# A change to a kernel

A Trainium2 kernel in raw Bass. Each change is traced through the code before it is run; then its result is given, and at the end why.

## The inputs

From the reference program:

~~~python
D_MODEL = 1024
BATCH = 1
SEQ = 512
DEPTH = 1
PLE_DIM = 256
NSA_HEADS = 8
NSA_KV_GROUPS = 2
NSA_REP = NSA_HEADS // NSA_KV_GROUPS
NSA_HEAD_DIM = 64
NSA_WIDTH = NSA_HEADS * NSA_HEAD_DIM
CMP_BLOCK = 32
CMP_STRIDE = 16
SEL_BLOCK = 64
N_SEL = 16
WINDOW = 512
SEL_Q_CHUNK = 16
MLA_HEADS = 8
Q_LORA = 256
KV_LORA = 128
QK_NOPE = 64
QK_ROPE = 32
V_DIM = 64
MLA_WIDTH = MLA_HEADS * V_DIM
ROPE_THETA = 10000.0
MAX_POS_OFFSET = 4096
D_FF = 2816
CONV_WIDTH = 3
Q_BLOCK = 128
EPS = 1e-6
NEG = -1e30
BIG = 1e9
IN_SIZES = (NSA_WIDTH, 6 * NSA_KV_GROUPS * NSA_HEAD_DIM, 3 * NSA_HEADS, Q_LORA, KV_LORA, QK_ROPE, 2 * D_MODEL)
N_IN = NSA_WIDTH + 6 * NSA_KV_GROUPS * NSA_HEAD_DIM + 3 * NSA_HEADS + Q_LORA + KV_LORA + QK_ROPE + 2 * D_MODEL
DEPTH_2 = 2
CHUNK = 64
N_A = DEPTH_2 // 2
N_B = DEPTH_2 - N_A
HGRN_EXPAND = 128
HGRN_HEADS = D_MODEL // 128
HGRN_FDIM = HGRN_HEADS * HGRN_EXPAND
HGRN_VDIM = D_MODEL // HGRN_HEADS
DIFF_HEADS = D_MODEL // 128
REL_BUCKETS = 32
def setup_inputs(seed=0):
    out = dict(first_inputs(seed))
    for name, value in second_inputs(seed + 1).items():
        if name != "x":
            out[name + "_2"] = value
    return out
def setup_inputs(seed=0):
    import zlib
    import numpy as np
    out = dict(_drawn_inputs(seed))
    spreads = {}
    factors = {'nsa_pos_k': 7.295,
     'nsa_ck_b1': 23.104,
     'nsa_cv_b1': 3.869,
     'mla_g_q': 3.298,
     'b_conv': 3.005,
     'b_norm_pre_2': 5.26,
     'b_norm_post_2': 2.934,
     'b_subln_2': 3.035}
    for name, (base, spread) in spreads.items():
        noise = np.random.default_rng([zlib.crc32(name.encode()), seed]).standard_normal(out[name].shape)
        drawn = base * np.exp(spread * noise) if base else spread * noise
        out[name] = jnp.asarray(drawn.astype(out[name].dtype))
    for name, factor in factors.items():
        out[name] = (out[name] * factor).astype(out[name].dtype)
    return out
~~~

## The kernel

This version passes the check below. Parts that the changes do not touch are left out, as marked.

~~~python
import math
from contextlib import ExitStack
import numpy as np
import concourse.bass as bass
from concourse import mybir
F32 = mybir.dt.float32
F32R = mybir.dt.float32r
I32 = mybir.dt.int32
U8 = mybir.dt.uint8
ALU = mybir.AluOpType
ACT = mybir.ActivationFunctionType
AX_X = mybir.AxisListType.X
P = 128
T, D = 512, 1024
TT = T // P
KD = D // P
# ... lines 17 to 20 left out
CMP_L, CMP_S = 32, 16
# ... lines 22 to 28 left out
NTOK = 3 * NH + QL + KVL + ROPE
O_MERGE = O_TOK + NTOK
FF = 2816
NFF = FF // P
# ... lines 33 to 36 left out
NFF2 = FF2 // P
LEVELS = (1, 2, 4, 8, 16, 32, 64)
HW2 = T // 2
BUCKETS, MAXDIST = 32, 128
LAM_INIT = 0.8 - 0.6 * math.exp(-0.3 * 1)
N_ROWS = 17
RAW, SLOT, HL = 2, 2048, 3
WHOLE = ("w_uq", "w_ukv")
BRANCHES = ("br_nsa", "br_mla")
# ... lines 46 to 51 stand in the diff
TRI = 1280
def rel_segments():
    half = BUCKETS // 2
    exact = half // 2
# ... lines 56 to 70 left out
def weight_slots(t):
    slots = []
    def add(name, i, *parts):
        slots.append((name, i, parts))
# ... lines 75 to 82 left out
    def blocks(name, w, b, i0=0):
# ... lines 84 to 142 left out
    for name in ("kq0",) + DENSE_KV:
# ... lines 144 to 146 left out
        else:
            for i in range(2):
                add(name, i, *[(lambda s, j=j: s.rearrange("p (k j c) -> p k j c", k=KD, j=2)[:, :, j, :],
                                w[:, (2 * p + i) * P:(2 * p + i + 1) * P].rearrange("(k p) c -> p k c", p=P))
                               for j, w in enumerate((t["w_kv_2"], t["b_w_q_2"][0]))])
    blocks4("d_out", t["b_w_out_2"][0])
    cols8("up1", t["mlp_w_up_2"][1], 0, FF2)
    rows2("down1", t["mlp_w_down_2"][1], NFF2)
    return slots
GROUPS = [("kv01", 2, "act"), ("q", 4, "act"), ("kv24", 2, "act"), ("kv35", 4, "vec"), ("tok", 4, "vec"),
# ... lines 157 to 164 stand in the diff
        out[name] = (at, reader, by[reader])
        at += n
        by[reader] += n
    return out
GT = group_table()
# ... lines 170 to 172 left out
NEXT = ("kv01", "up", "ple_gate", "qf0", "up0", "kq0", "up1")
# ... lines 174 to 185 left out
NORMS = ("mix", "ffn", "raw", "hgrn", "mlp0", "kvq", "mlp1")
ROWS = {"w_o": KD, "down": NFF, "ple_gate": KD, "h_out": KD, "down0": NFF2, "d_out": KD, "down1": NFF2}
BORDERS = {"w_o": "up", "down": "ple_gate", "h_out": "up0", "down0": "kq0", "d_out": "up1"}
EARLY = ("w_o", "down", "down0", "down1")
UNITS_NSA, UNITS_MLA, UNITS_DIFF = 2 * NH, MH, 2 * HH
TOKEN_MAJOR = ("kv35",)
TOKEN_BLOCKS = ("tok", "hi0", "hi1", "hg0", "hg1", "dv0", "dv1")
# ... lines 193 to 198 stand in the diff
    with ExitStack() as ctx:
        ctx.enter_context(nc.allow_non_contiguous_dma(reason="a few hundred biases and positions, once"))
        def sb(name, shape, dt=F32):
            return ctx.enter_context(nc.sbuf_tensor(name, shape, dt))
        def sem(name):
            return ctx.enter_context(nc.semaphore(name))
        bank = [ctx.enter_context(nc.psum_tensor(f"bank{i}", [P, 512], F32)) for i in range(8)]
        X_ = sb("X", [P, TT, D + 8])
        X = X_[:, :, 0:D]
        BIG = sb("BIG", [P, 8 * 2048 + 32])
        with ExitStack() as first:
            def sb1(name, shape):
                return first.enter_context(nc.sbuf_tensor(name, shape, F32))
            HT = sb1("HT", [P, KD, T])
            GM = sb1("GM", [P, 8192])
            PB = sb1("PB", [P, 5 * TRI])
            sb1("raw_below", [P, RAW * SLOT])
            turnbuf = sb1("turnbuf", [P, HL * 2 * D])
        HXh = sb("HXh", [P, KD, T], F32R)
        HX2h = sb("HX2h", [P, KD, T], F32R)
        HXl = sb("HXl", [P, KD, T], F32R)
        HX2l = sb("HX2l", [P, KD, T], F32R)
        PT = sb("pb_rest", [P, 5 * TRI - KD * T], F32R)
        raw = sb("raw", [P, RAW, SLOT])
        WHL = sb("WHL", [P, HL, 2, D], F32R)
        GB = sb("GB", [P, D])
# ... lines 225 to 256 left out
        uT = big(0, 8 * 2048).rearrange("p (f t) -> p f t", t=T)
# ... lines 258 to 294 left out
        def prob(p, x, qt):
# ... lines 296 to 299 left out
            at = 2 * ((p - 1 if 1 < p < P_MLA else p % P_MLA) % 3) + x
# ... lines 301 to 318 left out
        SC, TURN, OUT = (bank[5], bank[7]), bank[1], bank[3]
# ... lines 320 to 345 left out
        C_GQ, C_GKV, C_BCONV = 56, 58, 59
        NROW = 2 * FF // P
        C_CONV = C_BCONV + NROW
        CUT = 3 * NROW // 2
# ... lines 350 to 355 left out
        small_in, lam_in, mix_in, rows_in, pos_in, p_in, sub_in, head_gain_in = (sem(s) for s in (
            "small_in", "lam_in", "mix_in", "rows_in", "pos_in", "p_in", "sub_in", "head_gain_in"))
        ring_full = [sem(f"ring_full{i}") for i in range(RAW)]
        ring_used = sem("ring_used")
        consts = sem("consts")
        pool_chain, vec_chain, act_chain = sem("pool_chain"), sem("vec_chain"), sem("act_chain")
        cols_psum, cols_ready = sem("cols_psum"), sem("cols_ready")
        ss_ready, rstd_ready, xn_ready = sem("ss_ready"), sem("rstd_ready"), sem("xn_ready")
        tp_full, ht_act, ht_vec = sem("tp_full"), sem("ht_act"), sem("ht_vec")
        gates_late = sem("gates_late")
        y_full, y_half, yss_ready, yr_ready = sem("y_full"), sem("y_half"), sem("yss_ready"), sem("yr_ready")
        t_full, x_ready, gain_in = sem("t_full"), sem("x_ready"), sem("gain_in")
        ps_full = sem("ps_full")
        w_hi, w_lo, x_hi, x_lo = sem("w_hi"), sem("w_lo"), sem("x_hi"), sem("x_lo")
        kx_ready, w_scaled = sem("kx_ready"), sem("w_scaled")
        ps_free = {"act": sem("ps_free_act"), "vec": sem("ps_free_vec")}
        mss_ready, mr_ready, mtok_ready = sem("mss_ready"), sem("mr_ready"), sem("mtok_ready")
        mct_psum, mct_ready = sem("mct_psum"), sem("mct_ready")
        trig_arg, trig_ready, gates_ready = sem("trig_arg"), sem("trig_ready"), sem("gates_ready")
        hid_psum, hid_ready, kvc_psum, kvc_ready = (sem(s) for s in ("hid_psum", "hid_ready", "kvc_psum", "kvc_ready"))
        cs_psum, cs_shift, cs_exp, cs_prob, pc_psum, pc_ready = (sem(s) for s in (
            "cs_psum", "cs_shift", "cs_exp", "cs_prob", "pc_psum", "pc_ready"))
        s_full, p_biased, p_exp, p_scaled = (sem(s) for s in ("s_full", "p_biased", "p_exp", "p_scaled"))
        pt_psum, pt_act, pt_vec, pv_done, o_evac = (sem(s) for s in ("pt_psum", "pt_act", "pt_vec", "pv_done", "o_evac"))
        mq_psum, mq_copied, mk_copied, mtok_done = (sem(s) for s in ("mq_psum", "mq_copied", "mk_copied", "mtok_done"))
        mt_psum, mt_evac = sem("mt_psum"), sem("mt_evac")
        conv_act, conv_vec, gelu_ready, u_ready = (sem(s) for s in ("conv_act", "conv_vec", "gelu_ready", "u_ready"))
        ps_free["conv"] = conv_vec
# ... lines 384 to 389 stand in the diff
        kst_psum, kst_ready, kvs_psum, state_ready = (sem(s) for s in ("kst_psum", "kst_ready", "kvs_psum", "state_ready"))
        ho_psum, ho_ss, ho_r, on_ready, ot_psum, ot_evac = (sem(s) for s in (
            "ho_psum", "ho_ss", "ho_r", "on_ready", "ot_psum", "ot_evac"))
        rel_out, rel_in, hgz = sem("rel_out"), [sem(f"rel_in{h}") for h in range(HH)], sem("hgz")
        br_hi, br_lo = sem("br_hi"), sem("br_lo")
        vec_lam, act_lam, merged = sem("vec_lam"), sem("act_lam"), sem("merged")
        stored, first_in, cmp_in = sem("stored"), sem("first_in"), [sem(f"cmp_in{j}") for j in range(2)]
        table_in, last_half = sem("table_in"), sem("last_half")
        slots = weight_slots(t)
        slot_at = {(name, i): n for n, (name, i, _) in enumerate(slots)}
        def place(n):
            return n % RAW
        full_after, added = [], [0] * RAW
        for n, (_, _, parts) in enumerate(slots):
            added[place(n)] += 16 * (len(parts) - (n == 0))
# ... lines 405 to 411 stand in the diff
        class Chain:
            def __init__(self, eng, s):
                self.eng, self.s, self.n = eng, s, 0
# ... lines 415 to 417 left out
            def settle(self):
                self.eng.wait_ge(self.s, self.n)
# ... lines 420 to 427 left out
        HALF_FREE = {"h_out": 6, "d_out": 11}
        slot_free, unit_free, n_used = [], [], 0
        outs = {"w_o": (y_full, 4), "down": (y_full, 8), "ple_gate": (gate_psum, 4), "h_out": (y_full, 16),
# ... lines 431 to 437 stand in the diff
                    elif name in HALF_FREE and 2 * i + j == KD // 2 - 1:
                        unit_free.append((y_half, HALF_FREE[name]))
                    elif name in outs and 2 * i + j == ROWS[name] - 1:
                        unit_free.append(outs[name])
                    elif name in BRANCHES and j == 1:
                        unit_free.append((ps_full, GT["br"][0] + 8 * i + (8 if name == "br_mla" else 4)))
                    elif name in BRANCHES:
                        n_used += 1
                        unit_free.append((ring_used, n_used))
                    elif name in outs or name in TOKEN_MAJOR and j == 0 or name in TOKEN_BLOCKS and (i % 2, j) != (1, 1):
                        n_used += 1
                        unit_free.append((ring_used, n_used))
                    elif name in TOKEN_MAJOR:
# ... lines 451 to 456 stand in the diff
            else:
                slot_free.append((mq_psum, TT))
        last = len(slots)
# ... lines 460 to 479 stand in the diff
            return None if ring_before[w] is None else unit_free[ring_before[w]]
# ... lines 481 to 486 stand in the diff
            if slots[n][0] in ROWS or slots[n][0] in TOKEN_MAJOR + TOKEN_BLOCKS + BRANCHES + ("q", "ple"):
                return s[:, j * D:(j + 1) * D], lambda part: split_buf(w, part)
            return s.rearrange("p (k a c) -> p k a c", k=KD, a=2)[:, :, j, :], \
                lambda part: split_buf(w, part).rearrange("p (k c) -> p k c", k=KD)
        def ht0(n):
            return 8 * n + 8 * sum(1 for h in HALVES if h < n)
        def ybank(tt, h, r=0):
# ... lines 494 to 510 left out
        block = ctx.enter_context(nc.Block())
        @block.sync
        def _(sp):
            def row_tables():
# ... lines 515 to 521 left out
                for j in range(3):
                    for lo, hi in ((j * NROW, min((j + 1) * NROW, CUT)), (max(j * NROW, CUT), (j + 1) * NROW)):
                        if lo >= hi:
                            continue
                        part, r0 = (1, lo) if lo < CUT else (2, lo - CUT)
# ... lines 527 to 557 left out
        def _(pool):
# ... lines 559 to 579 left out
            def scaled(u):
                n, j = units[unit_at["kq0", 0] + u]
                pool.wait_ge(ring_full[place(n)], full_after[n])
# ... lines 583 to 596 left out
            def map_stats(h):
                i = HH + h
                o = orr[:, i % 2, :]
                pool.wait_ge(ho_ss, 4 * (i + 1))
                pool.wait_ge(on_ready, i - 1)
                chain(g.tensor_scalar(oss[:, i % 2, :], oss[:, i % 2, :], 1.0 / P, EPS, ALU.mult, ALU.add))
                chain.settle()
# ... lines 604 to 609 stand in the diff
                    if r:
                        pool.wait_ge(x_ready, 4 * r)
                    y0 = yss[:, 2 * tt:2 * tt + 1]
                    if r == 2:
                        chain(g.tensor_scalar(yms[:, tt:tt + 1], y0, EPS, None, ALU.add))
                    else:
                        chain(g.tensor_scalar(yms[:, tt:tt + 1], y0, yss[:, 2 * tt + 1:2 * tt + 2], EPS, ALU.add,
                                              ALU.add))
# ... lines 618 to 631 left out
                if r == 4:
                    pool.wait_ge(x_ready, 4 * r + 3)
                    scaled(2)
                    scaled(3)
                y_root(3)
                norm_tile(r + 1, 2)
                if halves:
# ... lines 639 to 645 stand in the diff
                    norm_tile(r + 1, TT - 1)
            def head_stats(i):
                pool.wait_ge(ho_ss, 4 * (i + 1))
                if i >= 2:
# ... lines 650 to 660 left out
            pool.dma_start(subg[:, :], t["b_subln_2"].to_broadcast([P, P])).then_inc(sub_in, 16)
            pool.dma_start(lamt[:, :, :], t["b_lambda_2"].to_broadcast([P, 4, DH])).then_inc(lam_in, 16)
# ... lines 663 to 668 left out
            chain(g.affine_select(out=rowok[:, 0:1], in_=rowok[:, 0:1], compare_op=ALU.is_ge, fill=0.0,
                                  base=-(CMP_L - 1), pattern=[[0, 1]], channel_multiplier=1))
# ... lines 671 to 779 left out
        def _(act):
# ... lines 781 to 783 left out
            def copy(dst, src, **k):
                return a.activation(dst, src, ACT.Copy, **k)
            done = [0]
            def split(w):
                while done[0] <= min(w, n_units - 1):
                    u = done[0]
                    if slots[units[u][0]][0][:2] in ("kq", "dv"):
# ... lines 791 to 796 stand in the diff
                    if free is not None:
                        act.wait_ge(*free)
                    src, dst = raw_unit(u)
                    copy(dst(0), src).then_inc(w_hi, 1)
                    done[0] += 1
            def rows_split(name, x, ready):
                nk, w = ROWS[name], unit_at[name, 0]
                def high(k):
                    act.wait_ge(*ready(k))
                    if k >= KD:
                        act.wait_ge(*unit_free[w + k - KD])
                    copy(row_x(name, k)[0], x[:, k, :]).then_inc(x_hi, 1)
                if name in EARLY:
                    split(w + 2)
                else:
                    for k in range(4):
                        high(k)
                        if k == 1:
                            split(w + 2)
                for k in range(nk):
                    if k + 4 < nk:
                        high(k + 4)
                    if k < nk - 3:
                        split(w + k + HL)
                if name in BORDERS:
                    split(unit_at[BORDERS[name], 0] + 1)
            def rows_begin(x, name, ready):
                for k in range(4):
                    act.wait_ge(*ready(k))
                    copy(row_x(name, k)[0], x[:, k, :]).then_inc(x_hi, 1)
            def wait_group(name, i):
                act.wait_ge(ps_full, GT[name][0] + i + 1)
# ... lines 829 to 840 left out
            def y_squares(r, tt, halves=range(2)):
# ... lines 842 to 846 left out
                for h in range(1) if r == 2 else halves:
# ... lines 848 to 851 left out
                    src, dst = (gate[:, tt, :], PB[:, 2048:3072]) if r == 2 else \
# ... lines 853 to 910 left out
            def evac(name, i, dst, func=ACT.Copy, **k):
                wait_group(name, i)
                return a.activation(dst, bank[(GT[name][0] + i) % 4][0:P, 0:dst.shape[-1]], func, **k)
# ... lines 914 to 1085 left out
            for i in range(3):
                act.wait_ge(mct_psum, i + 1)
                dst, c = ((cqT[:, 0, :], C_GQ), (cqT[:, 1, :], C_GQ + 1), (ckvT, C_GKV))[i]
# ... lines 1089 to 1103 left out
            for tt in range(TT):
                if tt + 1 < TT:
                    q_tokens(tt + 1)
                for i in range(4):
                    act.wait_ge(mt_psum, 4 * tt + i + 1)
                    dst = (mqT, mkT)[i % 2]
# ... lines 1110 to 1196 left out
            out_high(6)
            head_evac(b_)
            out_high(7)
            split(w + 7)
# ... lines 1201 to 1218 stand in the diff
                n = 4 * U_DIFF + 8 * h + (0, 2, 6)[i]
                for x in range(2):
                    for qt in PIECES[i]:
                        n += 1
# ... lines 1223 to 1226 left out
            def map_evac(h, i):
# ... lines 1228 to 1230 left out
                copy(map_turned(h)[:, 512 * i:512 * (i + 1)], TURN[:, :]).then_inc(pt_act, 1)
            def map_out_evac(h):
                act.wait_ge(ot_psum, HH + h + 1)
                copy(dQ[:, h, :], OUT[:, :]).then_inc(ot_evac, 1)
# ... lines 1235 to 1315 left out
        def _(vec):
# ... lines 1317 to 1329 left out
            def split(w):
                while done[0] <= min(w, n_units - 1):
                    u = done[0]
                    vec.wait_ge(w_hi, u + 1)
                    src, dst = raw_unit(u)
                    v.tensor_tensor(dst(1), src, dst(0).bitcast(F32), ALU.subtract).then_inc(w_lo, 1)
                    done[0] += 1
            def rows_split(name, x, begin=True):
                nk, w = ROWS[name], unit_at[name, 0]
                def low(k):
                    vec.wait_ge(x_hi, x0[name] + k + 1)
                    xh, xl = row_x(name, k)
                    v.tensor_tensor(xl, x[:, k, :], xh.bitcast(F32), ALU.subtract).then_inc(x_lo, 1)
                if begin:
                    for k in range(4):
                        low(k)
                        if k == 1 and name not in EARLY:
                            split(w + 2)
                    if name in EARLY:
                        return
                else:
                    split(w + 2)
                for k in range(nk):
                    if k + 4 < nk:
                        low(k + 4)
                    if k < nk - 3:
                        split(w + k + HL)
                if name in BORDERS:
                    split(unit_at[BORDERS[name], 0] + 1)
# ... lines 1359 to 1457 left out
            def wait_group(name, i):
                vec.wait_ge(ps_full, GT[name][0] + i + 1)
                return bank[(GT[name][0] + i) % 4]
# ... lines 1461 to 1523 left out
                v.tensor_copy(vsw[:, tt, :, :].rearrange("p j c -> p (j c)"), b[:, 0:256]).then_inc(ps_free["vec"], 1)
# ... lines 1525 to 1544 left out
                v.tensor_copy(tok[:, tt, :], b[:, 0:NTOK]).then_inc(ps_free["vec"], 1)
# ... lines 1546 to 1724 left out
                    v.tensor_tensor(mergedT[:, f, :], b[:, :], gm[:, f, :], ALU.mult).then_inc(ps_free["vec"], 1)
# ... lines 1726 to 1729 left out
                    v.tensor_tensor(tmp, b[:, :], gm[:, KD + f, :], ALU.mult).then_inc(ps_free["vec"], 1)
# ... lines 1731 to 1853 left out
            for p in range(HH // 2):
                a_, b_ = 2 * p - 2, 2 * p - 1
                for s in range(NL + 1):
# ... lines 1857 to 1871 left out
                    if s == 3 and p in (0, 2):
                        for tt in range(TT):
                            vec.wait_ge(ps_full, GT[f"hi{p // 2}"][0] + tt + 1)
# ... lines 1875 to 1889 left out
            out_low(6)
            out_low(7)
            split(w + 7)
# ... lines 1893 to 1907 stand in the diff
            w0 = unit_at["dv0", 0]
            def bias_ready(h):
                vec.wait_ge(rel_in[h], 32)
                for m in (2 * h, 2 * h + 1):
                    chain(v.memset(bias_master(m)[0:DH, T - DH:T], MASKED))
                chain.settle()
# ... lines 1914 to 1959 left out
                    v.tensor_copy(dV[:, tt, HALF * p:HALF * (p + 1)], DB[tt][:, :]).then_inc(ps_free["vec"], 1)
# ... lines 1961 to 2024 left out
        def _(pe):
# ... lines 2026 to 2030 left out
            def unit(name, i):
                w = unit_at[name, i]
                pe.wait_ge(w_lo, w + 1)
                return split_buf(w, 0), split_buf(w, 1)
# ... lines 2035 to 2048 left out
            def feature_product(b, w, x, k):
                m.matmul(b[:, :], w[0][:, k, :], x[0][:, k, :], start=(k == 0), stop=False)
                m.matmul(b[:, :], w[0][:, k, :], x[1][:, k, :], start=False, stop=False)
                return m.matmul(b[:, :], w[1][:, k, :], x[0][:, k, :], start=False, stop=(k == KD - 1))
# ... lines 2053 to 2069 left out
            def half_product(n, i, half):
                r, b = n - 1, bank[i]
                wh, wl = (y.rearrange("p (k c) -> p k c", k=KD) for y in unit(NEXT[n], i))
# ... lines 2073 to 2095 left out
            def split_features(name, n, norm=None, x=(HXh, HXl), i0=0):
                for i in range(i0, n):
                    w = [y.rearrange("p (k c) -> p k c", k=KD) for y in unit(name, i)]
                    begun = i == 0 and norm in (0, 1, 3, 4, 5, 6)
                    b = bank[GT[name][0] % 4] if begun else group(name, i)
                    for k in range(4 if begun else 0, KD):
                        if i == 0:
                            x_wait(norm, k)
                        ins = feature_product(b, w, x, k)
                    ins.then_inc(ps_full, 1)
            def split_tokens(name, n=D, x=(HXh, HXl), first_block=0):
                for s in range(first_block, -(-n // 256)):
                    c = min(256, n - 256 * s)
                    for half in range(2):
                        wh, wl = (w[:, 0:KD // 2 * c].rearrange("p (k c) -> p k c", c=c)
                                  for w in unit(name, 2 * s + half))
                        for tt in range(TT):
                            b = group(name, 4 * s + tt) if half == 0 else bank[(GT[name][0] + 4 * s + tt) % 4]
                            for k in range(KD // 2):
# ... lines 2115 to 2118 left out
                                ins = m.matmul(b[:, 0:c], xl, wh[:, k, :], start=False, stop=end)
                            if half == 1:
                                ins.then_inc(ps_full, 1)
                            elif tt == TT - 1:
                                ins.then_inc(ring_used, 1)
            def split_rows(name, s_last, norm=None, turn=None):
                nk = ROWS[name]
                def products(k, tt, wh, wl, halves=range(2)):
# ... lines 2127 to 2135 stand in the diff
                                           start=(k == 0 and i == 0), stop=(k == nk - 1 and i == 2))
                    return ins
                def x_ready_for(k):
                    if name == "ple_gate":
                        pe.wait_ge(ht_vec, ht0(2) + KD + k + 1)
                    else:
                        pe.wait_ge(x_lo, x0[name] + k + 1)
                if name == "ple_gate":
                    for half in range(2):
                        for k in range(3):
                            w = unit(name, k)
                            pe.wait_ge(ht_vec, ht0(2) + KD * half + k + 1)
                            for tt in (2 * half, 2 * half + 1):
                                if k == 0 and half == 0:
                                    pe.wait_ge(t_full, 8 + 2 * (tt + 3))
                                elif k == 0:
                                    pe.wait_ge(ht_vec, ht0(2) + KD + (6 if tt == 2 else 8))
# ... lines 2153 to 2215 left out
            def token_quarter(u):
                wh, wl = (w[:, 0:2 * NTOK].rearrange("p (k c) -> p k c", k=2) for w in unit("tok", u))
# ... lines 2218 to 2540 left out
            def level_product(p, s):
# ... lines 2542 to 2549 left out
                for x in range(2):
                    h = 2 * p + x
                    for c in range(TT):
                        cs_ = slice(c * P, (c + 1) * P)
                        if s:
                            at = x * HW2 + c * DH
# ... lines 2556 to 2565 left out
            def bank_wait(block, i):
# ... lines 2567 to 2570 left out
                _, reader, at = GT[DENSE[block - 1]]
                pe.wait_ge(ps_free[reader], at + i + 1)
            def dense(c, middle=None):
                block, u = divmod(c, 4)
# ... lines 2575 to 2582 left out
                wh, wl = (y.rearrange("p (k c) -> p k c", k=2) for y in unit(name, u))
# ... lines 2584 to 2597 left out
            def out_product(k, tts=range(TT), name="h_out", last=TT - 1):
                half, j, u = k // KD, k % 2, k // 2
                wh, wl = (y.rearrange("p (k c) -> p k c", k=2)[:, j, :] for y in unit(name, u))
# ... lines 2601 to 2603 left out
                for tt in tts:
                    if half == k == 0:
                        _, reader, at = GT["hg1" if name == "h_out" else "kq3"]
# ... lines 2607 to 2665 left out
            out_product(KD, (0, 2), last=2)
            out_product(KD + 1, (0, 2), last=2)
            for tt in range(TT):
                for k in range(KD + 2, 2 * KD):
# ... lines 2670 to 2678 stand in the diff
            def kv_dense(d, part=None):
                c, half = divmod(d, 2)
                block, u = divmod(c, 4)
                name = DENSE_KV[block]
                def bank_free(i):
                    if half or u and name[:2] == "dv":
                        return
                    if block:
                        _, reader, at = GT[DENSE_KV[block - 1]]
                        pe.wait_ge(ps_free[reader], at + i + 1)
                    elif i >= 2:
                        pe.wait_ge(ps_free["act"], GT["kq0"][2] + 2 * i - 3)
                if name[:2] == "kq":
# ... lines 2692 to 2696 left out
                    if half and part != 0:
                        ins.then_inc(ps_full, 1)
                    return
                wh, wl = (y.rearrange("p (k c) -> p k c", k=2) for y in unit(name, u))
                for tt in (2 * half, 2 * half + 1) if part is None else (2 * half + part,):
                    if u == 0:
                        if block:
                            _, reader, at = GT[DENSE_KV[block - 1]]
                            pe.wait_ge(ps_free[reader], at + tt + 1)
# ... lines 2706 to 2716 left out
            def map_scores(h, i):
# ... lines 2718 to 2722 left out
                for qt in PIECES[i]:
                    n = P * (qt + 1)
                    for x in range(2):
                        hs = slice(x * DH, (x + 1) * DH)
                        dst = SC[x][:, 384 if qt == 0 else 0:512 if qt == 0 else n]
# ... lines 2728 to 2834 left out
def kernel(**inputs):
# ... lines 2836 to 2839 left out
    for name in _INS:
        a = np.ascontiguousarray(inputs[name])
        arrays[f"in_{name}_dram"] = a
        args.append(nc.dram_tensor(f"in_{name}_dram", a.shape, mybir.dt.from_np(a.dtype), kind="ExternalInput").ap())
# ... lines 2844 to 2847 left out
~~~

## The check

Each version is built for the chip and then run in the instruction-level simulator with its race detector on. The run must end, and the outputs must be finite and agree with the reference within bounds. A version can fail by a data race, a semaphore race, a deadlock, NaN or inf, wrong values, a read of memory that it has not written, or a refusal by the build. The simulator fills memory that was never written with NaN and refuses most reads of bytes that still belong to an earlier tile.

## Change 1, to the kernel above

~~~diff
--- before.py
+++ after.py
@@ -46,6 +46,11 @@
 DENSE_KV = ("dv0", "kq1", "kq2", "dv1", "kq3")
 DENSE = ("hi0", "qf1", "hg0", "qf2", "hi1", "qf3", "hg1")
 HALF = D // 2
+UPS = ("up0", "up1")
+NCL, CL0 = 8, 6
+NPAIR = (NFF2 - NCL) // 2
+LHS = ("A11", "S2", "S1", "S3", "A12", "A22", "S4")
+NSUM = 7
 QOFF = {3: 0, 2: 512, 0: 896, 1: 1024}
 QORDER = (3, 2, 0, 1)
 PIECES = ((3,), (2, 0), (1,))
@@ -157,8 +162,8 @@
           ("merge", 16, "act"), ("br", 16, "vec"), ("up", 2 * NFF, "conv"),
           ("qf0", 4, "act"), ("hi0", 4, "vec"), ("qf1", 4, "act"), ("hg0", 4, "act"), ("qf2", 4, "act"),
           ("hi1", 4, "vec"), ("qf3", 4, "act"), ("hg1", 4, "act"),
-          ("up0", NFF2, "act"), ("kq0", 4, "act"), ("dv0", 4, "vec"), ("kq1", 4, "act"), ("kq2", 4, "act"),
-          ("dv1", 4, "vec"), ("kq3", 4, "act"), ("up1", NFF2, "act")]
+          ("up0", NCL, "act"), ("kq0", 4, "act"), ("dv0", 4, "vec"), ("kq1", 4, "act"), ("kq2", 4, "act"),
+          ("dv1", 4, "vec"), ("kq3", 4, "act"), ("up1", NCL, "act")]
 def group_table():
     at, by, out = 0, {"act": 0, "vec": 0, "conv": 0}, {}
     for name, n, reader in GROUPS:
@@ -193,6 +198,12 @@
 J_MLA, J_DIFF = UNITS_NSA, UNITS_NSA + UNITS_MLA
 P_MLA, P_ALL = UNITS_NSA // 2, (UNITS_NSA + UNITS_MLA) // 2
 U_DIFF = J_DIFF
+def strassen_slot(name, i):
+    return name in UPS and CL0 <= 2 * i < CL0 + 2 * NPAIR
+def tile_of(c):
+    return c if c < CL0 else c + 2 * NPAIR
+def up_done(l, c):
+    return NFF + NCL * l + c + 1
 def job_of(u):
     return u if u < U_DIFF else J_DIFF + (u - U_DIFF) // 2
 def program(nc, t, out):
@@ -384,6 +395,10 @@
         pt_in_psum, pt_hi, pt_lo, gate_psum, gate_ready, eg_ready = (sem(s) for s in (
             "pt_in_psum", "pt_hi", "pt_lo", "gate_psum", "gate_ready", "eg_ready"))
         relu_ready = sem("relu_ready")
+        lhs_sum, rhs_part, rhs_sum, rhs_hi, rhs_lo = (sem(s) for s in (
+            "lhs_sum", "rhs_part", "rhs_sum", "rhs_hi", "rhs_lo"))
+        st_full, st_keep, st_sum, sq_ready = (sem(s) for s in (
+            "st_full", "st_keep", "st_sum", "sq_ready"))
         lv_ready, lv_psum, lv_masked, hs_ready = (sem(s) for s in ("lv_ready", "lv_psum", "lv_masked", "hs_ready"))
         klv_ready, s_set, s_grown, ks_ready = (sem(s) for s in (
             "klv_ready", "s_set", "s_grown", "ks_ready"))
@@ -405,7 +420,11 @@
             full_after.append(added[place(n)])
         units, unit_at = [], {}
         for n, (name, i, _) in enumerate(slots):
-            if name not in WHOLE:
+            if strassen_slot(name, i):
+                for j, part in enumerate(LHS):
+                    unit_at[name, part, i - CL0 // 2] = len(units)
+                    units.append((n, j))
+            elif name not in WHOLE:
                 for j in range(2):
                     unit_at[name, 2 * i + j] = len(units)
                     units.append((n, j))
@@ -431,7 +450,11 @@
                 "down0": (y_full, 20), "d_out": (y_full, 24), "down1": (y_full, 28)}
         for n, (name, i, _) in enumerate(slots):
             g0 = GT[name][0] if name in GT else None
-            if name not in WHOLE:
+            if strassen_slot(name, i):
+                for j in range(len(LHS)):
+                    unit_free.append((st_full, len(LHS) * (NPAIR * int(name[2:]) + i - CL0 // 2) + j + 1))
+                slot_free.append((w_lo, len(unit_free)))
+            elif name not in WHOLE:
                 for j in range(2):
                     if name == "ple":
                         unit_free.append((y_full, 12))
@@ -451,6 +474,9 @@
                         unit_free.append((ps_full, g0 + 4 * (i + 1)))
                     elif name in TOKEN_BLOCKS:
                         unit_free.append((ps_full, g0 + 4 * (i // 2 + 1)))
+                    elif name in UPS:
+                        f = 2 * i + j
+                        unit_free.append((ps_full, g0 + (f if f < CL0 else f - 2 * NPAIR) + 1))
                     else:
                         unit_free.append((ps_full, g0 + 2 * i + j + 1))
                 slot_free.append((w_lo, len(unit_free)))
@@ -460,20 +486,49 @@
         n_units = sum(1 for n, _ in units if n < last)
         extra = {unit_at[NEXT[n], 0] + j: j for n in HALVES if n not in (0, 3) for j in range(2)}
         extra.update({unit_at["ple", 0]: 0, unit_at["ple", 1]: 1, unit_at["qf0", 3]: 0})
-        ring_place, ring_before, latest = {}, {}, {}
+        ring_place, ring_before, latest, half_place = {}, {}, {}, 0
         for w in range(n_units):
             if w not in extra:
-                ring_place[w] = len(ring_place) % HL
-                ring_before[w] = latest.get(ring_place[w])
-                latest[ring_place[w]] = w
+                n = 1 if strassen_slot(*slots[units[w][0]][:2]) else 2
+                ring_place[w] = half_place % (2 * HL)
+                ring_before[w] = latest.get(ring_place[w] + n - 1)
+                for h in range(n):
+                    latest[ring_place[w] + h] = w
+                half_place += n
+        def upto(w):
+            return max(u for u, b in ring_before.items() if b is not None and b <= w)
         extra_free = {"up": unit_free[unit_at["w_o", 3]], "ple_gate": unit_free[unit_at["down", 3]],
                       "ple": unit_free[unit_at["ple_gate", 1]], "qf0": (y_full, 12), "up0": (on_ready, HH),
                       "kq0": unit_free[unit_at["down0", 3]], "up1": (ot_psum, 2 * HH)}
+        def lhs(n, part):
+            if part in ("S1", "S2", "S4"):
+                x = {"S1": GB[:, 0:HALF], "S2": GB[:, HALF:D], "S4": PB[:, 5888:6400]}[part]
+                return x.rearrange("p (k c) -> p k c", k=KD // 2)
+            a, h = (1, 0) if part == "S3" else (int(part[1]) - 1, int(part[2]) - 1)
+            return raw[:, place(n), :].rearrange("p (h k a c) -> p h k a c", h=2, k=KD // 2, a=2)[:, h, :, a, :]
+        def rhs(part):
+            h, c = int(part[1]) - 1, int(part[2]) - 1
+            return tuple(x[:, h * KD // 2:(h + 1) * KD // 2, c * HW2:(c + 1) * HW2] for x in (HXh, HXl))
+        def rhs_sums(i):
+            x = (HX2l, HX2h)[i // 2][:, :, :].rearrange("p k t -> p (k t)")
+            return tuple(x[:, D * (2 * (i % 2) + part):D * (2 * (i % 2) + part + 1)]
+                         .rearrange("p (k c) -> p k c", k=KD // 2) for part in range(2))
+        def rhs_raw(i, part=1):
+            x = (PB[:, 0:4 * D], GM[:, 0:4 * D])[i // 2]
+            return x[:, D * (2 * (i % 2) + part):D * (2 * (i % 2) + part + 1)].rearrange("p (k c) -> p k c", k=KD // 2)
+        st_m1, st_u2, st_u4 = (PB[:, 5120 + HW2 * i:5120 + HW2 * (i + 1)] for i in range(3))
+        def st_bank(q, i):
+            return bank[4 * (1 - q % 2) + i // 2][:, HW2 * (i % 2):HW2 * (i % 2 + 1)]
+        def relu_buf(l, c):
+            n = (NCL * l + c) % 2
+            return PB[:, 4096 + 512 * n:4608 + 512 * n]
         def split_buf(w, part):
             if w in extra:
                 k = 4 * extra[w] + 2 * part
                 return HX2h[:, k:k + 2, :].rearrange("p k t -> p (k t)")
-            return WHL[:, ring_place[w], part, :]
+            at = HALF * (ring_place[w] % 2)
+            n = HALF if strassen_slot(*slots[units[w][0]][:2]) else D
+            return WHL[:, ring_place[w] // 2, part, at:at + n]
         def split_free(w):
             if w in extra:
                 return extra_free[slots[units[w][0]][0]]
@@ -481,6 +536,8 @@
         def raw_unit(w):
             n, j = units[w]
             s = raw[:, place(n), :]
+            if strassen_slot(*slots[n][:2]):
+                return lhs(n, LHS[j]), lambda part: split_buf(w, part).rearrange("p (k c) -> p k c", k=KD // 2)
             if slots[n][0] == "tok":
                 k = 2 * NTOK
                 return s[:, j * k:(j + 1) * k], lambda part: split_buf(w, part)[:, 0:k]
@@ -604,6 +661,50 @@
                 chain(g.tensor_tensor(o, oss[:, i % 2, :], negh[:, 0:1].to_broadcast([P, TT]), ALU.pow))
                 chain.settle()
                 g.tensor_tensor(o, o, arec[:, h % 3, 0, :], ALU.mult).then_inc(ho_r, 1)
+            def block_sums(l, gain):
+                n, name = 4 + 2 * l, UPS[l]
+                def lhs_sums(q, parts):
+                    i = slot_at[name, CL0 // 2 + q]
+                    at = 4 * (NPAIR * l + q)
+                    for part in parts:
+                        if part == "S1":
+                            pool.wait_ge(ring_full[place(i)], full_after[i])
+                            if q:
+                                pool.wait_ge(w_lo, unit_at[name, "S1", q - 1] + 1)
+                            g.tensor_tensor(lhs(i, "S1"), lhs(i, "A21"), lhs(i, "A22"), ALU.add).then_inc(lhs_sum, 1)
+                        elif part == "S2":
+                            pool.wait_ge(lhs_sum, at + 1)
+                            g.tensor_tensor(lhs(i, "S2"), lhs(i, "S1"), lhs(i, "A11"),
+                                            ALU.subtract).then_inc(lhs_sum, 1)
+                        elif part == "S3":
+                            g.tensor_tensor(lhs(i, "S3"), lhs(i, "A11"), lhs(i, "A21"),
+                                            ALU.subtract).then_inc(lhs_sum, 1)
+                        else:
+                            pool.wait_ge(lhs_sum, at + 2)
+                            if q:
+                                pool.wait_ge(w_lo, unit_at[name, "S4", q - 1] + 1)
+                            g.tensor_tensor(lhs(i, "S4"), lhs(i, "A12"), lhs(i, "S2"),
+                                            ALU.subtract).then_inc(lhs_sum, 1)
+                pool.wait_ge(x_ready, 4 * n)
+                pool.wait_ge(ht_vec, ht0(n) + 2 * KD)
+                g.tensor_tensor(rhs_raw(0, 0), rhs("B12")[1].bitcast(F32), rhs("B11")[1].bitcast(F32),
+                                ALU.subtract).then_inc(rhs_part, 1)
+                pool.wait_ge(rhs_sum, 2 * l + 2)
+                pool.wait_ge(ps_full, GT[name][0] + 2)
+                g.tensor_tensor(rhs_raw(2), rhs_raw(1), rhs("B11")[0].bitcast(F32), ALU.subtract).then_inc(rhs_part, 1)
+                g.tensor_tensor(rhs_raw(3), rhs("B21")[0].bitcast(F32), rhs_raw(1), ALU.subtract).then_inc(rhs_part, 1)
+                pool.wait_ge(t_full, 8 * n)
+                lhs_sums(0, ("S1", "S2", "S3"))
+                pool.wait_ge(rhs_part, 5 * l + 2)
+                g.tensor_tensor(rhs_raw(2), rhs_raw(2), rhs("B11")[1].bitcast(F32), ALU.subtract).then_inc(rhs_part, 1)
+                pool.wait_ge(rhs_part, 5 * l + 3)
+                g.tensor_tensor(rhs_raw(3), rhs_raw(3), rhs("B21")[1].bitcast(F32), ALU.add).then_inc(rhs_part, 1)
+                lhs_sums(0, ("S4",))
+                for q in range(1, NPAIR):
+                    lhs_sums(q, ("S1", "S2", "S3", "S4"))
+                pool.wait_ge(w_lo, unit_at[name, "S4", NPAIR - 1] + 1)
+                if gain is not None:
+                    pool.dma_start(GB[:, :], gain.to_broadcast([P, D])).then_inc(gain_in, 16)
             def resid(r):
                 def y_root(tt):
                     pool.wait_ge(yss_ready, ycount(r, tt) + (2 if r != 2 else 1))
@@ -639,7 +740,9 @@
                     norm_tile(r + 1, 3)
                 nxt = (None, t["g_post_ffn"], t["g_ple"], t["a_norm_post_2"], t["mlp_norm_post_2"][0:1],
                        t["b_norm_post_2"], t["mlp_norm_post_2"][1:2])
-                if r + 1 < 7:
+                if r in (3, 5):
+                    block_sums((r - 3) // 2, nxt[r + 1])
+                elif r + 1 < 7:
                     pool.wait_ge(t_full, 8 * (r + 1))
                     pool.dma_start(GB[:, :], nxt[r + 1].to_broadcast([P, D])).then_inc(gain_in, 16)
                 if not halves:
@@ -791,6 +894,10 @@
                         act.wait_ge(w_scaled, u - unit_at["kq0", 0] + 1)
                     elif u == 0:
                         act.wait_ge(first_in, 16)
+                    elif strassen_slot(*slots[units[u][0]][:2]) and LHS[units[u][1]][0] == "S":
+                        name, i = slots[units[u][0]][:2]
+                        q = NPAIR * int(name[2:]) + i - CL0 // 2
+                        act.wait_ge(lhs_sum, 4 * q + int(LHS[units[u][1]][1]))
                     else:
                         act.wait_ge(ring_full[place(units[u][0])], full_after[units[u][0]])
                     free = split_free(u)
@@ -1201,18 +1308,52 @@
             split(unit_at["up0", 0] + 1)
             border(3)
             def mlp(name, l):
-                base = NFF2 * l
-                for f in range(NFF2):
-                    n = base + f
-                    if n >= 2:
-                        act.wait_ge(u_ready, NFF + n - 1)
-                    evac(name, f, PB[:, 3072 + 512 * (n % 2):3584 + 512 * (n % 2)], ACT.Relu) \
+                def ready(k):
+                    if CL0 <= k < CL0 + 2 * NPAIR:
+                        q = (k - CL0) // 2
+                        return sq_ready, NPAIR * l + q + 1
+                    return u_ready, up_done(l, k if k < CL0 else k - 2 * NPAIR)
+                def plain(c):
+                    if l or c >= 2:
+                        act.wait_ge(u_ready, up_done(l, c - 2) if c >= 2 else up_done(0, NCL + c - 2))
+                    wait_group(name, c)
+                    a.activation(relu_buf(l, c), bank[c % 4 if c < CL0 else c][:, :], ACT.Relu) \
                         .then_inc(ps_free["act"], 1)
-                    if f < NFF2 - 1:
-                        split(unit_at[name, f] + HL)
-                    if f == NFF2 - 2:
-                        rows_begin(uT, f"down{l}", lambda k: (u_ready, NFF + NFF2 * l + k + 1))
-                rows_split(f"down{l}", uT, lambda k: (u_ready, NFF + NFF2 * l + k + 1))
+                def rhs_high(i):
+                    act.wait_ge(*((rhs_sum, 2 * l + i + 1) if i < 2 else (rhs_part, 5 * l + i + 2)))
+                    copy(rhs_sums(i)[0], rhs_raw(i)).then_inc(rhs_hi, 1)
+                for c in range(CL0):
+                    plain(c)
+                    if c < 2:
+                        rhs_high(c)
+                    split(upto(unit_at[name, c]) if c >= 2 else unit_at[name, 4])
+                    if c == 4:
+                        rhs_high(2)
+                        rhs_high(3)
+                def squares(q):
+                    n, f = NPAIR * l + q, CL0 + 2 * q
+                    x = uT[:, f:f + 2, :].rearrange("p f t -> p (f t)")
+                    act.wait_ge(st_sum, NSUM * (n + 1))
+                    chain(a.activation(x, x, ACT.Relu))
+                    chain.settle()
+                    a.activation(x, x, ACT.Square).then_inc(sq_ready, 1)
+                for q in range(NPAIR):
+                    n = NPAIR * l + q
+                    act.wait_ge(st_full, len(LHS) * n + 2)
+                    if n:
+                        act.wait_ge(st_sum, NSUM * n - 2)
+                    copy(st_m1, st_bank(q, 0)).then_inc(st_keep, 1)
+                    for part in LHS:
+                        split(upto(unit_at[name, part, q]))
+                        if part == "S2" and q:
+                            squares(q - 1)
+                squares(NPAIR - 1)
+                plain(CL0)
+                split(unit_at[name, NFF2 - 2] + HL)
+                act.wait_ge(st_full, len(LHS) * NPAIR * (l + 1))
+                rows_begin(uT, f"down{l}", ready)
+                plain(CL0 + 1)
+                rows_split(f"down{l}", uT, ready)
             mlp("up0", 0)
             border(4)
             def map_exp(h, i):
@@ -1893,15 +2034,74 @@
             split(unit_at["up0", 0] + 1)
             border(3)
             def mlp(name, l):
-                for f in range(NFF2):
-                    n = NFF2 * l + f
-                    if f == NFF2 - 1:
-                        rows_split(f"down{l}", uT)
-                    vec.wait_ge(ps_free["act"], GT[name][2] + f + 1)
-                    r = PB[:, 3072 + 512 * (n % 2):3584 + 512 * (n % 2)]
-                    v.tensor_tensor(uT[:, f, :], r, r, ALU.mult).then_inc(u_ready, 1)
-                    if f < NFF2 - 1:
-                        split(unit_at[name, f] + HL)
+                nh = 4 + 2 * l
+                def squared(c):
+                    vec.wait_ge(ps_free["act"], GT[name][2] + c + 1)
+                    r = relu_buf(l, c)
+                    v.tensor_tensor(uT[:, tile_of(c), :], r, r, ALU.mult).then_inc(u_ready, 1)
+                def rhs_low(i):
+                    vec.wait_ge(rhs_hi, 4 * l + i + 1)
+                    if i == 1:
+                        vec.wait_ge(rhs_part, 5 * l + 3)
+                    v.tensor_tensor(rhs_sums(i)[1], rhs_raw(i), rhs_sums(i)[0].bitcast(F32),
+                                    ALU.subtract).then_inc(rhs_lo, 1)
+                vec.wait_ge(ht_vec, ht0(nh) + 2 * KD)
+                chain(v.tensor_tensor(rhs_raw(0), rhs("B12")[0].bitcast(F32), rhs("B11")[0].bitcast(F32),
+                                      ALU.subtract))
+                chain.settle()
+                vec.wait_ge(rhs_part, 5 * l + 1)
+                v.tensor_tensor(rhs_raw(0), rhs_raw(0), rhs_raw(0, 0), ALU.add).then_inc(rhs_sum, 1)
+                vec.wait_ge(rhs_sum, 2 * l + 1)
+                chain(v.tensor_tensor(rhs_raw(1), rhs("B22")[0].bitcast(F32), rhs_raw(0), ALU.subtract))
+                chain.settle()
+                v.tensor_tensor(rhs_raw(1), rhs_raw(1), rhs("B22")[1].bitcast(F32), ALU.add).then_inc(rhs_sum, 1)
+                squared(0)
+                rhs_low(0)
+                squared(1)
+                squared(2)
+                split(upto(unit_at[name, 2]))
+                squared(3)
+                rhs_low(1)
+                split(upto(unit_at[name, 3]))
+                squared(4)
+                split(upto(unit_at[name, 4]))
+                rhs_low(2)
+                squared(5)
+                for q in range(NPAIR):
+                    n, at = NPAIR * l + q, len(LHS) * (NPAIR * l + q)
+                    c11, c12 = (uT[:, CL0 + 2 * q, HW2 * i:HW2 * (i + 1)] for i in range(2))
+                    c21, c22 = (uT[:, CL0 + 2 * q + 1, HW2 * i:HW2 * (i + 1)] for i in range(2))
+                    def add(dst, x, j):
+                        v.tensor_tensor(dst, x, st_bank(q, j), ALU.add).then_inc(st_sum, 1)
+                    split(upto(unit_at[name, "S4", q - 1] if q else unit_at[name, CL0 - 1]))
+                    vec.wait_ge(st_full, at + 2)
+                    vec.wait_ge(st_keep, n + 1)
+                    add(st_u2, st_m1, 1)
+                    if q == 0:
+                        rhs_low(3)
+                    split(upto(unit_at[name, "A11", q]))
+                    split(upto(unit_at[name, "S2", q]))
+                    vec.wait_ge(st_full, at + 4)
+                    vec.wait_ge(st_sum, NSUM * n + 1)
+                    add(st_u4, st_u2, 2)
+                    add(c21, st_u2, 3)
+                    vec.wait_ge(st_sum, NSUM * n + 2)
+                    add(c22, st_u4, 3)
+                    split(upto(unit_at[name, "S1", q]))
+                    split(upto(unit_at[name, "S3", q]))
+                    vec.wait_ge(st_full, at + 6)
+                    add(c11, st_m1, 4)
+                    vec.wait_ge(st_sum, NSUM * n + 3)
+                    add(c21, c21, 5)
+                    split(upto(unit_at[name, "A12", q]))
+                    vec.wait_ge(st_full, at + 7)
+                    add(c12, st_u4, 6)
+                    split(upto(unit_at[name, "A22", q]))
+                split(upto(unit_at[name, "S4", NPAIR - 1]))
+                squared(CL0)
+                split(unit_at[name, NFF2 - 2] + HL)
+                rows_split(f"down{l}", uT)
+                squared(CL0 + 1)
                 rows_split(f"down{l}", uT, False)
             mlp("up0", 0)
             border(4)
@@ -2127,9 +2327,12 @@
                     xh, xl = (x[:, tt * P:(tt + 1) * P] for x in row_x(name, k))
                     if k == 0 and name == "w_o":
                         pe.wait_ge(ps_free["vec"], GT["br"][2] + (14, 16, 10, 12)[tt])
-                    elif k == 0 and tt == (0 if name == "down" else 2) and name in EARLY:
-                        up = {"down": "up", "down0": "up0", "down1": "up1"}[name]
-                        pe.wait_ge(ps_free[GT[up][1]], GT[up][2] + (2 * NFF if up == "up" else NFF2))
+                    elif k == 0 and tt == 0 and name == "down":
+                        pe.wait_ge(ps_free[GT["up"][1]], GT["up"][2] + 2 * NFF)
+                    elif k == 0 and tt == 1 and name in EARLY and name != "down":
+                        pe.wait_ge(ps_free["act"], GT[UPS[int(name[4:])]][2] + NCL)
+                    elif k == 0 and tt == 2 and name in EARLY and name != "down":
+                        pe.wait_ge(st_sum, NSUM * NPAIR * (int(name[4:]) + 1))
                     for i, (x, w) in enumerate(((xh, wh), (xh, wl), (xl, wh))):
                         for h in halves:
                             ins = m.matmul(ybank(tt, h, 1 if name == "down" else 0)[:, :], x, w[:, h * HALF:(h + 1) * HALF],
@@ -2670,9 +2873,46 @@
                     if tt == TT - 1 and k in (KD + 4, 2 * KD - 2):
                         turn_tile(4, int(k > KD + 4))
                     out_product(k, (tt,))
+            def block_pairs(l):
+                name = UPS[l]
+                def block(q, part, x, i):
+                    w = unit_at[name, part, q]
+                    pe.wait_ge(w_lo, w + 1)
+                    wh, wl = (split_buf(w, j).rearrange("p (k c) -> p k c", k=KD // 2) for j in range(2))
+                    dst = st_bank(q, i)
+                    for k in range(KD // 2):
+                        m.matmul(dst, wh[:, k, :], x[0][:, k, :], start=(k == 0), stop=False)
+                        m.matmul(dst, wh[:, k, :], x[1][:, k, :], start=False, stop=False)
+                        ins = m.matmul(dst, wl[:, k, :], x[0][:, k, :], start=False, stop=(k == KD // 2 - 1))
+                    ins.then_inc(st_full, 1)
+                for q in range(NPAIR):
+                    if q == 1:
+                        pe.wait_ge(ps_free["act"], GT[name][2] + CL0)
+                    elif q:
+                        pe.wait_ge(st_sum, NSUM * (NPAIR * l + q - 1))
+                    block(q, "A11", rhs("B11"), 0)
+                    if q == 0:
+                        pe.wait_ge(rhs_lo, 4 * l + 2)
+                    block(q, "S2", rhs_sums(1), 1)
+                    block(q, "S1", rhs_sums(0), 2)
+                    if q == 0:
+                        pe.wait_ge(rhs_lo, 4 * l + 3)
+                    block(q, "S3", rhs_sums(2), 3)
+                    block(q, "A12", rhs("B21"), 4)
+                    if q == 0:
+                        pe.wait_ge(rhs_lo, 4 * l + 4)
+                    block(q, "A22", rhs_sums(3), 5)
+                    block(q, "S4", rhs("B22"), 6)
+                pe.wait_ge(st_sum, NSUM * (NPAIR * (l + 1) - 1))
+                for c in range(CL0, NCL):
+                    w = [y.rearrange("p (k c) -> p k c", k=KD) for y in unit(name, tile_of(c))]
+                    for k in range(KD):
+                        ins = feature_product(bank[c], w, (HXh, HXl), k)
+                    ins.then_inc(ps_full, 1)
             def mlp(l):
                 norm_halves(4 + 2 * l)
-                split_features(f"up{l}", NFF2, None, i0=4)
+                split_features(f"up{l}", CL0, None, i0=4)
+                block_pairs(l)
                 split_rows(f"down{l}", y_full, None, 5 if l == 0 else None)
             mlp(0)
             norm_halves(5)
~~~

### Trace

1. Hunks in order.
- Constants: `NCL, CL0 = 8, 6`, `NPAIR`, seven `LHS` parts, `NSUM = 7`.
- `GROUPS`: up0 and up1 shrink to 8 groups.
- Helpers `strassen_slot`, `tile_of`, `up_done`; nine new semaphores.
- `units`, `unit_free`: seven units per Strassen slot, freed by `st_full`.
- The WHL ring counts half places; `upto`; views `lhs` (GB, PB, raw), `rhs`, `rhs_sums` (HX2l, HX2h), `rhs_raw` (PB, GM), `st_m1/u2/u4`, `st_bank`, `relu_buf`.
- Pool: `block_sums`, called from `resid` for r = 3, 5.
- Act: `lhs_sum` wait in `split`; new `mlp`.
- Vec: new `mlp`.
- PE: new bank waits in `products`; `block_pairs`.

2. Sizes. The definition of `FF2` is left out. `uT` spans 8*2048/512 = 32 tiles, which fits NFF2 = 32, NPAIR = 12. Slots 3..14 are Strassen slots (tiles 6..29); tiles 0..5, 30, 31 stay plain. Twelve pairs of seven half places give 84, a multiple of 6, so plain units return to even places.

3. Algebra. T1 = B12−B11, T2 = B22−T1. `rhs_raw(2)` = T2−B11 = B22−B12, using B11 because T1 = B12−B11 gives T2 = B22−B12+B11. `rhs_raw(3)` = B21hi − T2 + B21lo = B21−T2. Products: P0 = A11·B11, P1 = S2·T2, P2 = S1·T1, P3 = S3·T3, P4 = A12·B21, P5 = A22·(B21−T2), P6 = S4·B22. Winograd wants U2 = P0+P1, C11 = P0+P4, C21 = U2+P3+P5, C22 = U2+P2+P3, C12 = U2+P2+P6. The adds are `st_u2 = m1+P1`, `st_u4 = u2+P2`, `c21 = u2+P3` then `+P5`, `c22 = u4+P3`, `c11 = m1+P4`, `c12 = u4+P6`. All match.

4. Aliased memory. Allocation is in order. First scope: HT 4096, GM 8192, PB 6400 words. Second scope: HXh on HT, HX2h on GM[0:4096], HXl on GM[4096:8192], HX2l on PB[0:4096], PT on PB[4096:6400]. So `rhs_raw(0)` = PB[1024:2048] is the same memory as `rhs_sums(0)[1]` in HX2l, and the low part is computed in place. `rhs_raw(0, 0)` = PB[0:1024] is later overwritten by `rhs_sums(0)[0]`; vec reads it before `rhs_sum` 1, which `rhs_high(0)` waits for. Each region is written under PB or GM before it is read under that name. Whether the simulator treats a later write under HX2l as a change of owner matters for `rhs_low`: the high write goes to different bytes than `rhs_raw(i)`, and the low write comes with or after the read, so no stale-owner read shows. `st_m1`, `st_u2`, `st_u4`, S4 and `relu_buf` are written under PB first.

5. In-place overwrite of T2. Pool reads `rhs_raw(1)` in its second and third `rhs_part` increments; `rhs_low(1)` waits `rhs_part, 5*l+3`. Closed. `rhs_high(2)` waits 5l+4, `rhs_high(3)` 5l+5, the final pool writes.

6. GM[0:4096] is HX2h, which holds the `extra` units up0,0 and up0,1 in HX2h[:, 0:8]. Pool overwrites it after `ps_full, GT[name][0] + 2`, when groups 0 and 1 have finished. Closed. HX2l: do earlier readers remain when pool and vec write PB[0:2048]? They wait `ht_vec, ht0(n) + 2*KD`; the users of HX2l are left out.

7. Pool chains. S2 waits `lhs_sum at+1`. S2 overwrite for q ≥ 1: its earlier readers are act and vec splits of S2 q−1 and pool S4 q−1. The wait on `w_lo` is for S1 q−1, which comes after S2 in unit order, so the splits are covered. Pool's own S4 q−1 read of S2 against the S2 q write: S2 q waits for S1 q to complete, an instruction issued after S4 q−1, same partitions per core. S1 q overwrites what S2 q−1 read, whose completion was awaited at `at+2`.

8. S3 is written in place on A21 in raw. Its reader S1 completed (`at+1`). Raw refill waits `w_lo` of the slot's last unit S4, which follows `lhs_sum` 4q+4, so all pool reads of the slot are done. Act's non-S units wait `ring_full`.

9. PSUM banks. `st_bank(q, i)`: q even uses banks 4..7, q odd banks 0..3; products i and i+1 share a bank. Act copies `st_bank(q, 0)` after `st_full 7n+2`, when both halves are written; vec reads half 1 after `st_keep`. Vec reads 2, 3 after at+4, 4, 5 after at+6, and 6 after at+7; no product 7 exists. A second `start=True` in the bank clears only bits, after product i has finished, as the Trainium skill's PSUM page states. Reuse at q ≥ 2 waits `st_sum 7*(n−1)`, all adds of q−2. q = 1 waits for the six plain evacuations of banks 0..3.

10. q = 0 writes banks 4..7 with no own wait. Earlier readers are the y stage and the `ht` evacuations. PE waits `rhs_lo` only after A11; but its `w_lo` wait for A11 follows vec's `ht_vec` wait and everything act did before the split. Tiles 30, 31 go to banks 6, 7 after `st_sum 7*11`, covering q = 10, the last user of banks 4..7. Closed.

11. down0 at k = 0. tt = 1 waits for all eight plain evacuations; tt = 2 waits all `st_sum`; tt = 0 waits for nothing new. `ybank` is left out; the pattern fits tt 0 on banks 4, 5, tt 1 on 6, 7, tt 2 on 0, 1. Banks 4, 5 were freed by the wait in step 10.

12. Ring and deadlock, q = 0. After unit 5, act `split(upto(5))` covers half units whose predecessor is ≤ 5: places 0..5 hold units 3, 4, 5 in some rotation, so A11 through A22 are all split: at c=3 A11, S2; c=4 S1, S3; c=5 A12, A22. S2 needs `lhs_sum` 2; pool reaches that after `ps_full` +2, `rhs_sum` and `t_full`, none later than act's position. Raw slot 3 needs slot 1 free (unit 3 low), done by vec before `squared(3)`. Act at c = 1 splits unit 4; PE needs `w_lo` of unit 2, assumed split in `border`, which is left out. Vec reaches `split(upto(2))` only after `squared(2)`, so unit 2 must be split earlier; PE's group 3 needs unit 3. `up0` units 0, 1 are extra, so `upto(2)` is unit 5 and the count shifts by none: the ring holds 2, 3, 4, then 5. Places thus carry 3, 4, 5 as stated.

13. Steady state. Each half unit's predecessor is six earlier: A11 q+1 follows S2 q, S4 q follows A11 q. Act splits S4 q after `st_keep`, needing pool S4 q, which waits `w_lo` S4 q−1. A11 q+1 needs its slot loaded, freed by S4 q−1. S2 q+1 needs pool S1 q+1 (`w_lo` S1 q, done). Vec's splits follow the same order with adds after the matching `st_full`. `st_m1` rewrite waits `st_sum 7n−2`, which covers add 5 (`c11`). `st_u2` and `st_u4` rewrites are vec after vec, with `st_full` and `w_hi` waits between but no direct `st_sum` wait for add 7; `st_u4` waits `7n+1`, which covers it. `st_u2` is covered through `st_keep`. No cycle appears.

14. GB. S1 and S2 overwrite the gain after `t_full, 8*n`, equal to the old 8(r+1); the gain DMA waits `w_lo` of the last S4. S4 q = 0 and `st_m1` reuse PT bytes whose earlier users are left out. Vec instructions take one PSUM input; pool touches SBUF only.

15. Weighing. No fault follows from the printed lines. The riskiest access is the unsplit unit 2 before `squared(2)` and the in-place `rhs_low(1)`, closed by `vec.wait_ge(rhs_part, 5 * l + 3)`. Precision stays hi/lo. The forecast is a pass, with residual risk in unseen `border` and `ybank`.

Verdict before the run: it passes the check (chance of passing: 62 in 100).

### Result

The version passed the check.

## Why change 1 passed

A near version failed with a data race:

~~~text
PsumBankConflict: PSUM bank conflict (core 0): Activation READ(bank4) and the earlier PE WRITE(bank4) both use PSUM bank 4, partitions 0-31, and nothing orders them: the earlier instruction is PE instruction #6300 and engine Activation is only synchronized with PE instructions through #6288.
Prior Instruction I-15947 :  PE Matmult out=[dt.float32@bank4_set+256:[[512, 128], [1, 256]]] in=[dt.float32r@HX2l_set+2816:[[4096, 128], [1, 256]], dt.float32r@WHL_set+1920:[[6144, 128], [1, 128]]] start_tensor_calc=False stop_tensor_calc=True tile_size=(128, 128) tile_position=(0, 0)  update:S[st_full]++1
[cut]
~~~

From that version to this one:

~~~diff
--- before.py
+++ after.py
@@ -1340,7 +1340,7 @@
                 for q in range(NPAIR):
                     n = NPAIR * l + q
-                    act.wait_ge(st_full, len(LHS) * n + 1)
+                    act.wait_ge(st_full, len(LHS) * n + 2)
                     if n:
-                        act.wait_ge(st_sum, NSUM * (n - 1) + 5)
+                        act.wait_ge(st_sum, NSUM * n - 2)
                     copy(st_m1, st_bank(q, 0)).then_inc(st_keep, 1)
                     for part in LHS:
@@ -2081,18 +2081,16 @@
                         rhs_low(3)
                     split(upto(unit_at[name, "A11", q]))
-                    vec.wait_ge(st_full, at + 3)
+                    split(upto(unit_at[name, "S2", q]))
+                    vec.wait_ge(st_full, at + 4)
                     vec.wait_ge(st_sum, NSUM * n + 1)
                     add(st_u4, st_u2, 2)
-                    split(upto(unit_at[name, "S2", q]))
-                    vec.wait_ge(st_full, at + 4)
+                    add(c21, st_u2, 3)
                     vec.wait_ge(st_sum, NSUM * n + 2)
                     add(c22, st_u4, 3)
-                    add(c21, st_u2, 3)
                     split(upto(unit_at[name, "S1", q]))
-                    vec.wait_ge(st_full, at + 5)
-                    add(c11, st_m1, 4)
                     split(upto(unit_at[name, "S3", q]))
                     vec.wait_ge(st_full, at + 6)
-                    vec.wait_ge(st_sum, NSUM * n + 4)
+                    add(c11, st_m1, 4)
+                    vec.wait_ge(st_sum, NSUM * n + 3)
                     add(c21, c21, 5)
                     split(upto(unit_at[name, "A12", q]))
~~~

The tightest place is `st_bank`: products i and i+1 share one PSUM bank, 256 columns each. The deciding rule is on the Trainium skill's PSUM page: two engines on one bank and quadrant at once collide even on disjoint columns, so a read of one half must be ordered against the writes of the other half too.

`act.wait_ge(st_full, len(LHS) * n + 2)` does this before `copy(st_m1, st_bank(q, 0))`. The near version waited for `+ 1`.

Its message fits. I-15947 writes `bank4_set+256` from `HX2l_set+2816`, which is `rhs_sums(1)[0]` at k = 3 (2048 + 768): the last matmul of `block(q, "S2", rhs_sums(1), 1)` at an even q, likely 0. Activation was ordered only through #6288, twelve instructions before #6300, and one block has twelve matmuls. The message is cut before the Activation instruction. The `st_m1` copy is the read that fits: it reads bank 4 at an even q, and its `+ 1` wait orders it only through the end of the A11 block.

The `st_sum` wait in that hunk keeps its value: 7(n−1)+5 = 7n−2.

The vector hunk drops the same pattern, `at + 3` and `at + 5`, and reads halves 2 and 4 only after `at + 4` and `at + 6`. A conflict there is not run.

Vec reads half 1 after `st_keep`, so it does not meet the Activation read in that bank. The simulator pass settles nothing about the chip.

The trace in hindsight. Step 9 decided it: every reader of a shared bank waits for both halves (7n+2, at+4, at+6). Step 15 named other accesses as riskiest; the near run failed on this one.

Step 12 is false in "Act at c = 1 splits unit 4": `split(... unit_at[name, 4])` already runs at c = 0, so the call at c = 1 splits nothing.

Steps 2 (`FF2`), 6 and 14 (earlier users of HX2l and PT), 11 (`ybank`) and 12 (`border` splitting unit 2) rested on left-out lines; step 4 assumed in-order allocation. The pass settles these for the simulator. No step checked `bank[c % 4]` against `GT[name][0]`; 124 and 156 are multiples of 4.

To carry over. When a change packs two matmul groups into halves of one PSUM bank, check that each ScalarE or VectorE read of either half is ordered against both groups, as here by waiting for the increment of the later group in that bank, and that the two reading engines are ordered against each other.
